# A change to a kernel

A Trainium2 kernel in raw Bass. Each change is traced through the code before it is run; then its result is given, and at the end why.

## The inputs

From the reference program:

~~~python
D_MODEL = 1024
BATCH = 1
SEQ = 512
DEPTH = 1
DEC_BATCH = 8
DEC_SEQ = 16
PAST_LEN = 512
CHUNK = 64
QBLOCK = 128
DA_HEADS = 4
DA_DV = D_MODEL // 2 // DA_HEADS
DA_DH = DA_DV // 2
DA_QK = DA_HEADS * 2 * DA_DH
DA_WIDTH = DA_HEADS * DA_DV
GDN_HEADS = 4
GDN_DV = D_MODEL // 2 // GDN_HEADS
GDN_DK = GDN_DV
GDN_WIDTH = GDN_HEADS * GDN_DV
GDN_QKV = GDN_HEADS * (2 * GDN_DK + GDN_DV)
CONV_W = 4
IN_COLS = 2 * DA_QK + DA_WIDTH + GDN_QKV + 2 * GDN_HEADS + GDN_WIDTH
MIX_WIDTH = DA_WIDTH + GDN_WIDTH
X_HEADS = 4
X_DH = D_MODEL // X_HEADS
N_MEM = 256
N_GROUPS = 4
E_PER_GROUP = 8
N_EXPERTS = N_GROUPS * E_PER_GROUP
TOP_K = 2
D_EXPERT = 256
NORM_EPS = 1e-6
NEG_INF = -1e30
kernel_name = 'hybrid_diffattn_gdn_hmoe_stream_step'
~~~

The reference program's inputs, by name, type and shape:

~~~text
x_prompt: float32 [1, 512, 1024]
x_sample: float32 [8, 16, 1024]
cache_diff_k: float32 [1, 8, 512, 4, 128]
cache_diff_v: float32 [1, 8, 512, 4, 128]
state_gdn_conv: float32 [1, 8, 3, 1536]
state_gdn: float32 [1, 8, 4, 128, 128]
cache_mem_k: float32 [1, 8, 256, 4, 256]
cache_mem_v: float32 [1, 8, 256, 4, 256]
mem_prompt: float32 [1, 256, 1024]
g_mix: float32 [1, 1024]
w_in: float32 [1, 1024, 3592]
lam_q1: float32 [1, 64]
lam_k1: float32 [1, 64]
lam_q2: float32 [1, 64]
lam_k2: float32 [1, 64]
g_subln: float32 [1, 128]
conv_w: float32 [1, 4, 1536]
a_log: float32 [1, 4]
dt_bias: float32 [1, 4]
g_gdn_out: float32 [1, 128]
w_out: float32 [1, 1024, 1024]
g_cross: float32 [1, 1024]
g_mem: float32 [1, 1024]
w_ck: float32 [1, 1024, 1024]
w_cv: float32 [1, 1024, 1024]
w_cq: float32 [1, 1024, 1024]
w_co: float32 [1, 1024, 1024]
g_ffn: float32 [1, 1024]
w_grp: float32 [1, 1024, 4]
b_grp: float32 [1, 4]
w_rt: float32 [1, 1024, 32]
b_rt: float32 [1, 32]
w_gate: float32 [1, 32, 1024, 256]
w_up: float32 [1, 32, 1024, 256]
w_down: float32 [1, 32, 256, 1024]
g_final: float32 [1024]
~~~

## The kernel

This version passes the check below. Parts that the changes do not touch are left out, as marked.

~~~python
from contextlib import ExitStack
import numpy as np
import concourse.bass as bass
from concourse import mybir
F32 = mybir.dt.float32
U32 = mybir.dt.uint32
ALU = mybir.AluOpType
ACT = mybir.ActivationFunctionType
AX = mybir.AxisListType
P = 128
D = 1024
KC = D // P
NT = 5
NTP = 4
SEQ = 512
NB = 8
TB = 16
H = 4
# ... lines 19 to 32 left out
GW = 3 + SEQ + NB * (TB + 3)
GS = 3 + SEQ
# ... lines 35 to 87 left out
    def arm(self, eng):
        for sem, n, _ in self.groups:
            eng.sem_inc(sem, 2 * n)
    def __getitem__(self, name):
        return self.groups[self.of[name][0]][0]
    def after(self, it, name):
        i, k = self.of[name]
        n = self.groups[i][1]
        return it * n + (k + 1 + 2 * n)
    def step(self, name):
        i, k = self.of[name]
        group = self.groups[i]
        assert group[2] % group[1] == k, (name, k, group)
        group[2] += 1
        return group[0]
def weight_jobs():
    own = lambda what: [(what, t, 0) for t in range(NT)]
    wide = lambda what, n: [(what, m, c) for m in range(n) for c in range(2)]
    project = (
        [("dq", m, c) for m in range(4) for c in range(2)] + own("dk") + own("dv")
        + [("conv", m, c) for m in range(12) for c in range(2)] + [("gab", 0, c) for c in range(2)] + own("gz")
    )
    mix = [("mix", t, n) for n in range(2) for t in range(NTP)] + [("mix", NTP, n) for n in range(2)]
    memory = [("mk", t, n) for n in range(2) for t in range(2)] + [("mv", t, n) for n in range(2) for t in range(2)]
    return {"project": project, "mix": mix, "memory": memory, "cq": wide("cq", KC),
            "co": [("co", t, n) for n in range(2) for t in range(NTP)] + [("co", NTP, n) for n in range(2)]}
JOBS = weight_jobs()
ORDER = [job for group in ("project", "mix", "memory", "cq", "co") for job in JOBS[group]]
JOB_BANK = [7 if job[0] == "mix" and job[1] < NTP else n % (2 if job[0] in ("conv", "gz", "gab") else 4)
# ... lines 117 to 127 left out
LAST_OF = {job[0]: n for n, job in enumerate(ORDER)}
UNIT = {}
for _n, _u in enumerate(
    ["dq", "dk", "dv", "conv0", "conv1", "conv2", "gz"] + [f"da{b}" for b in range(NB)]
# ... lines 132 to 145 left out
GDN_PE = ("tokqk cum gcum chq chk kk kq Mt tokv sq2 sq2t x1 sq4 sq4t x2 sq8 x3 "
# ... lines 147 to 150 left out
def build_encoder_step(nc, a):
    ctx = ExitStack()
    with ctx:
# ... lines 154 to 162 left out
        act_a = sb("act_a", [P, KC, NT * P])
# ... lines 164 to 166 left out
        gz = sb("gz", [P, NT, 512])
# ... lines 168 to 175 left out
        def C(name, h=None):
            at, n = CONST_AT[name]
            v = const[:, at:at + n]
            return v if h is None else v.unsqueeze(1).to_broadcast([P, h, n])
# ... lines 180 to 190 left out
        bank = [ctx.enter_context(nc.psum_tensor(f"bank{i}", [P, 512], F32)) for i in range(8)]
# ... lines 192 to 200 left out
        s_job = sem("jobs_computed")
# ... lines 202 to 209 left out
        def all_taken(eng, last):
            for e in ("act", "dve"):
                if TAKEN[e][last]:
                    eng.wait_ge(s_taken[e], TAKEN[e][last])
# ... lines 214 to 255 left out
        def norm_dve_out(dve, k, t, gain, dst):
            for i, ab in enumerate("ab"):
                dve.wait_ge(n_pe[k][f"tr{t}{ab}"], n_pe[k].after(0, f"tr{t}{ab}"))
                o = dst[:, 4 * i:4 * i + 4, t * P:(t + 1) * P]
                g = gain[:, 4 * i:4 * i + 4].unsqueeze(2).to_broadcast([P, 4, P])
# ... lines 261 to 292 left out
        def run_jobs(pe, names, src, between=None, only=None, chunks=range(KC)):
            at = -1
            for n, job in enumerate(ORDER):
# ... lines 296 to 311 left out
                for c in chunks:
# ... lines 313 to 321 left out
                    else:
                        w = co_chunk(jb, c) if what == "co" else slot(unit)[:, c, :]
                        mm = nc.tensor.matmul(out[:, :], src[:, c, ja * P:(ja + 1) * P], w, start=c == 0, stop=c == KC - 1)
                        if c == KC - 1:
                            mm.then_inc(s_job, 1)
                    if between is not None:
                        between(at, c)
                if what in ("dq", "conv", "cq", "gab") and chunks[-1] == KC - 1:
                    mm.then_inc(s_job, 1)
        gabT = act_b[0:8, 4480:4480 + NT * P]
        gab = bank[3][:, 0:8 * NT]
        def take_jobs(me, eng, names, dst, between=None, only=None):
            at = -1
            for n, job in enumerate(ORDER):
# ... lines 336 to 340 left out
                eng.wait_ge(s_job, n + 1)
                for i, (o, b, scale) in enumerate(dst(job, bank[JOB_BANK[n]])):
                    if me == "dve" and job[0] in ("mix", "co"):
                        ins = nc.vector.tensor_tensor(o, b, o, ALU.add)
                    elif me == "act":
                        ins = nc.scalar.mul(o, b, scale) if scale != 1.0 else nc.scalar.copy(o, b)
# ... lines 347 to 351 left out
        def project_dst(job, b):
# ... lines 353 to 364 left out
            return [({"dk": dk_tok, "dv": dv, "gz": gz}[what][:, ja, :], b[:, :], 1.0)]
# ... lines 366 to 371 left out
        def load_weight(eng, name, src, cols):
# ... lines 373 to 376 left out
            if n - 2 in LAST_JOB:
                eng.wait_ge(s_job, LAST_JOB[n - 2] + 1)
# ... lines 379 to 386 left out
        nexp_a = little(4)
        glog = little(4 * NT)
        beta = little(4 * NT)
        tz, te = little(4 * NT), little(4 * NT)
# ... lines 391 to 393 left out
        p_dve = steps("prep_dve", "lam0 lam1 nlam sign sign2 gsub hist kT0 kT1 kT2 kT3 kT4 na z az "
# ... lines 395 to 411 left out
        def prep_dve_a(dve):
            p_dve.arm(dve)
# ... lines 414 to 416 left out
            nc.vector.tensor_tensor(l4[:, :, 0, :], l4[:, :, 0, :], l4[:, :, 1, :], ALU.mult).then_inc(p_dve.step("lam0"), 1)
            dve.wait_ge(p_dve["lam0"], p_dve.after(0, "lam0"))
            nc.vector.tensor_reduce(lamp, l4[:, :, 0, :], AX.X, ALU.add).then_inc(p_dve.step("lam1"), 1)
            dve.wait_ge(p_act["lam"], p_act.after(0, "lam"))
            nc.vector.scalar_tensor_tensor(nlam, lame[:, 1:2], -LAM_INIT, lame[:, 0:1], ALU.add, ALU.subtract).then_inc(p_dve.step("nlam"), 1)
            dve.wait_ge(p_dve["nlam"], p_dve.after(0, "nlam"))
            nc.vector.tensor_tensor(row_sign, C("map1"), nlam, ALU.mult).then_inc(p_dve.step("sign"), 1)
            dve.wait_ge(p_dve["sign"], p_dve.after(0, "sign"))
            nc.vector.tensor_tensor(row_sign, row_sign, C("map0"), ALU.add).then_inc(p_dve.step("sign2"), 1)
            nc.vector.tensor_scalar(gdn_g[:, 0:128], gdn_g[:, 0:128], 1.0 - LAM_INIT, None, ALU.mult).then_inc(p_dve.step("gsub"), 1)
# ... lines 427 to 430 left out
            ins.then_inc(p_dve.step("hist"), 1)
        def prep_act_a(act):
            p_act.arm(act)
            act.wait_ge(p_dve["lam1"], p_dve.after(0, "lam1"))
            nc.scalar.activation(lame, lamp, ACT.Exp).then_inc(p_act.step("lam"), 1)
            nc.scalar.activation(nexp_a, alog, ACT.Exp).then_inc(p_act.step("ea"), 1)
# ... lines 437 to 439 left out
            pe.wait_ge(s_hist, 16)
            pe.wait_ge(n_dve["mix"][f"ev{NT - 1}b"], n_dve["mix"].after(0, f"ev{NT - 1}b"))
            for m in range(12):
                mm = nc.tensor.transpose(bank[7][:, 24 * m:24 * m + 24], hist[:, m * P:(m + 1) * P], ident[0:24, 0:24])
            mm.then_inc(p_pe.step("hist"), 1)
        def prep_pe_b(pe):
            for t in range(NT):
                pe.wait_ge(taken(ORDER.index(("dk", t, 0))), taken_count(ORDER.index(("dk", t, 0))))
                if t >= 2:
                    pe.wait_ge(p_dve[f"kT{t - 2}"], p_dve.after(0, f"kT{t - 2}"))
                else:
                    pe.wait_ge(n_dve["mix"][f"ev{NT - 1}b"], n_dve["mix"].after(0, f"ev{NT - 1}b"))
                for h in range(H):
                    mm = nc.tensor.transpose(quarters(bank[4 + t % 2])[:, h, :], dk_tok[:, t, h * P:(h + 1) * P], ident)
                mm.then_inc(p_pe.step(f"kT{t}"), 1)
        def tails_pe(pe):
            pe.wait_ge(d_act["p1"], d_act.after(UN - 1, "p1"))
            all_taken(pe, LAST_OF["gab"])
            for t in range(NT):
                mm = nc.tensor.transpose(gab[:, 8 * t:8 * t + 8], gabT[:, t * P:(t + 1) * P], ident[0:8, 0:8])
            mm.then_inc(p_pe.step("gab"), 1)
            pe.wait_ge(c_pool["tail1"], c_pool.after(11, "tail1"))
            pe.wait_ge(d_act["aT"], d_act.after(UN - 1, "aT"))
            for g in range(3):
                if g == 2:
                    pe.wait_ge(p_dve["tt0"], p_dve.after(0, "tt0"))
                for i in range(4):
                    mm = nc.tensor.transpose(bank[4 + g % 2][0:27, i * P:(i + 1) * P], tails[:, 4 * g + i, :], ident)
                mm.then_inc(p_pe.step(f"tt{g}"), 1)
        def turn_k_dve(dve):
# ... lines 470 to 476 stand in the diff
            dve.wait_ge(p_pe["gab"], p_pe.after(0, "gab"))
            g3 = gab.rearrange("p (t c) -> p t c", t=NT)
            def wide(v):
                return v.unsqueeze(1).to_broadcast([P, NT, 4])
            v3 = lambda v: v.rearrange("p (t c) -> p t c", t=NT)
# ... lines 482 to 487 stand in the diff
            dve.wait_ge(p_act["l"], p_act.after(0, "l"))
            nc.vector.tensor_scalar(tz, tz, 0.0, None, ALU.max).then_inc(p_dve.step("sp0"), 1)
# ... lines 490 to 496 stand in the diff
            nc.vector.reciprocal(beta, beta).then_inc(p_dve.step("b2"), 1)
        def prep_act_b(act):
            act.wait_ge(p_pe["gab"], p_pe.after(0, "gab"))
            act.wait_ge(p_dve["az"], p_dve.after(0, "az"))
            nc.scalar.activation(te, te, ACT.Exp, scale=-1.0).then_inc(p_act.step("e"), 1)
            act.wait_ge(p_act["e"], p_act.after(0, "e"))
            nc.scalar.activation(te, te, ACT.Ln, bias=C("ones")[:, 0:1]).then_inc(p_act.step("l"), 1)
            nc.scalar.activation(beta.rearrange("p (t c) -> p t c", t=NT),
                                            gab.rearrange("p (t c) -> p t c", t=NT)[:, :, 4:8], ACT.Exp, scale=-1.0).then_inc(p_act.step("eb"), 1)
        NY = GW - 3
        c_mul = steps("conv_products", "m0 m1 m2 m3")
        c_pool = steps("conv_pool", "tail0 tail1 y1 y2 y3")
        c_act = steps("conv_silu", "silu0 silu3 silu6 silu9 gz")
        taps = scr[:, :, :].rearrange("p a b -> p (a b)")[:, 0:4 * NY].rearrange("p (j c) -> p j c", j=CONV)
        def conv_act_one(act, m):
            for jb in range(2):
                n = ORDER.index(("conv", m, jb))
                act.wait_ge(taken(n), taken_count(n))
            if m == 0:
                c_mul.arm(act)
                act.wait_ge(p_dve["hist"], p_dve.after(0, "hist"))
                act.wait_ge(p_pool["zero"], p_pool.after(0, "zero"))
                act.wait_ge(n_pe["mix"][f"tr{NT - 1}b"], n_pe["mix"].after(0, f"tr{NT - 1}b"))
            act.wait_ge(c_pool["y3"], c_pool.after(m - 1, "y3"))
            for j in range(CONV):
                nc.scalar.mul(taps[:, j, :], cv[:, m, j:j + NY], convw[:, m, j:j + 1]).then_inc(c_mul.step(f"m{j}"), 1)
        def conv_pool_one(pool, m):
            for jb in range(2):
                n = ORDER.index(("conv", m, jb))
                pool.wait_ge(taken(n), taken_count(n))
# ... lines 527 to 534 left out
        def gate_act(act):
            act.wait_ge(taken(LAST_OF["gz"]), taken_count(LAST_OF["gz"]))
            act.wait_ge(taken(LAST_OF["gz"] - 1), taken_count(LAST_OF["gz"] - 1))
            nc.scalar.activation(gz[:, :, :], gz[:, :, :], ACT.Silu).then_inc(c_act.step("gz"), 1)
        UN = NTP * H
        da_out = spare[0].rearrange("p (h t) -> p h t", h=H)
        moved = steps("da_outputs", "moved")
# ... lines 542 to 551 left out
        o_act = steps("da_out_act", "sq mix")
# ... lines 553 to 555 left out
        def b4(v):
            return v.unsqueeze(2).to_broadcast([P, 4, P])
        def h4(v):
            return v.rearrange("p (h c) -> p h c", h=4)
        def beside(u):
            if u < 12:
                return [ORDER.index(("conv", u, jb)) for jb in range(2)]
            return [ORDER.index(("gab", 0, c)) for c in range(2)] if u == 12 else [ORDER.index(("gz", u - 13, 0))]
        def da_pe(pe):
            d_pe.arm(pe)
            o_pe.arm(pe)
            for u in range(UN + 2):
                t, h = divmod(u, H)
                q = u % 2
                if u < UN:
                    if u == 0:
                        all_taken(pe, LAST_OF["dv"])
                        pe.wait_ge(p_dve["kT4"], p_dve.after(0, "kT4"))
# ... lines 574 to 580 left out
                run_jobs(pe, ("conv", "gz", "gab"), act_a, None, beside(u)[:1])
# ... lines 582 to 591 left out
                run_jobs(pe, ("conv", "gz", "gab"), act_a, None, beside(u)[1:])
                if u < UN:
                    pe.wait_ge(d_act["aT"], d_act.after(u, "aT"))
                    if h == 0 and t >= 2:
                        pe.wait_ge(o_act["mix"], o_act.after(t - 2, "mix"))
# ... lines 597 to 600 left out
        def da_dve(dve):
            d_dve.arm(dve)
            o_dve.arm(dve)
            for u in range(UN + 2):
# ... lines 605 to 616 left out
                if h == 0 and t >= 1:
                    head_norm_dve(dve, o_dve, o_act, o_pool, t - 1, bank[6 + (t - 1) % 2], gdn_g[:, 0:128], osq, on)
# ... lines 619 to 628 left out
                take_jobs("dve", dve, ("conv", "gz", "gab"), project_dst, None, beside(u))
        def head_norm_dve(dve, s, s_act, s_pool, t, b, gain, osq, on, part=None):
# ... lines 631 to 633 left out
            if part != 0:
# ... lines 635 to 637 left out
                nc.vector.tensor_tensor(h4(on), h4(on), gain.unsqueeze(1).to_broadcast([P, 4, P]), ALU.mult).then_inc(s.step("og"), 1)
# ... lines 639 to 643 left out
        def da_act(act):
            d_act.arm(act)
            o_act.arm(act)
            c_act.arm(act)
            for u in range(UN + 2):
                t, h = divmod(u, H)
                q = u % 2
                n = P * (t + 1)
                if u < UN:
                    act.wait_ge(d_dve["mx"], d_dve.after(u, "mx"))
                    if u >= 2:
                        act.wait_ge(d_pe["tr"], d_pe.after(u - 2, "tr"))
                    for m in range(2):
                        nc.scalar.activation(prob[q][:, m, 0:n], bank[2 + m][:, 0:n], ACT.Exp, bias=nmax[q][:, m:m + 1],
                                             accum_out=psum_p[q][:, m:m + 1]).then_inc(d_act.step(f"p{m}"), 1)
                if 1 <= u <= 12:
                    conv_act_one(act, u - 1)
                take_jobs("act", act, ("conv", "gz", "gab"), project_dst, None, beside(u)[:1])
                if h == 0 and t >= 1:
                    act.wait_ge(o_pe["oT"], o_pe.after(t - 1, "oT"))
                    nc.scalar.copy(da_out[:, :, (t - 1) * P:t * P], quarters(bank[6 + (t - 1) % 2])).then_inc(o_act.step("mix"), 1)
                if u < UN:
                    act.wait_ge(d_pe["tr"], d_pe.after(u, "tr"))
                    if u >= 2:
                        act.wait_ge(d_pe["pv"], d_pe.after(u - 2, "pv"))
                    nc.scalar.copy(aT[q][:, 0:n], bank[4 + q][:, 0:n]).then_inc(d_act.step("aT"), 1)
                take_jobs("act", act, ("conv", "gz", "gab"), project_dst, None, beside(u)[1:])
                if u < UN and h == H - 1:
                    act.wait_ge(d_pe["pv"], d_pe.after(u, "pv"))
                    nc.scalar.activation(osq, bank[6 + t % 2][:, :], ACT.Square).then_inc(o_act.step("sq"), 1)
                if u >= 4 and (u - 4) % 3 == 0 and u <= 13:
                    m = u - 4
# ... lines 676 to 685 stand in the diff
            pool.wait_ge(p_dve["hist"], p_dve.after(0, "hist"))
            pool.wait_ge(p_pool["zero"], p_pool.after(0, "zero"))
            for u in range(UN + 2):
                if u % H == 0 and u >= H:
                    head_norm_pool(pool, o_pool, o_dve, u // H - 1)
                if 1 <= u <= 12:
                    conv_pool_one(pool, u - 1)
        STAGES = 8
        sq_ = spare[1][:, 0:512].rearrange("p (h t) -> p h t", h=H)
        sk_ = spare[1][:, 512:1024].rearrange("p (h t) -> p h t", h=H)
        sv_ = spare[1][:, 1024:1536]
        s_aT = spare[1][:, 1536:1536 + 336]
        s_q = spare[0][:, 0:256].rearrange("p (c r) -> p c r", r=32)
        s_P, s_sn, s_cm = spare[0][:, 256:896], spare[0][:, 896:1024], spare[0][:, 1024:1088]
        s_o = spare[0][:, 1088:1344]
        s_KT = act_b[:, 0:2048]
        da_oT = act_b[:, 4608:5120].rearrange("p (h t) -> p h t", h=H)
        s_mx, s_sum = little(4), little(4)
        das_pe = steps("da_stream_pe", "f0 f1 f2 f3 sc pT pv oT")
        das_dve = steps("da_stream_dve", "q f1 f3 sn mx mx2 mxm sum r c cm pT")
        das_act = steps("da_stream_act", "f0 f2 p pn pv o")
        das_copy = steps("da_stream_sample", "q k v zq za")
        def kv_slot(first_unit, k, cross):
            w = W[:, (first_unit + k) % 2, 0:4096]
            n = 2 if cross else 4
            return (w[:, 0:2048].rearrange("p (m c) -> p m c", m=n), w[:, 2048:4096].rearrange("p (m c) -> p m c", m=n))
        def streams_sync(sp, first_unit, ck, cvv, s_pe, part=None):
            def one(b, k):
                if isinstance(b, int):
                    sp.wait_ge(s_job, LAST_JOB[first_unit + b - 2] + 1)
                else:
                    sp.wait_ge(s_pe["pv"], s_pe.after(b - 2, "pv"))
                kk, vv = kv_slot(first_unit, k, ck.shape[4] != 128)
                def src(c):
                    v = c[0][b] if isinstance(b, int) else c[0][bass.ds(b, 1)].rearrange("o t h c -> (o t) h c")
# ... lines 721 to 770 left out
        def das_act_stage(act, b, stage):
            if stage in (0, 2):
                act.wait_ge(das_pe[f"f{stage}"], das_pe.after(b, f"f{stage}"))
                nc.scalar.copy(s_KT[:, 512 * stage:512 * stage + 512], bank[6][:, :]).then_inc(das_act.step(f"f{stage}"), 1)
# ... lines 775 to 780 left out
            elif stage == 6:
                act.wait_ge(das_pe["pv"], das_pe.after(b, "pv"))
                nc.scalar.copy(s_o[:, 0:P], bank[6][:, 0:P]).then_inc(das_act.step("pv"), 1)
            elif stage == 7:
                act.wait_ge(das_pe["oT"], das_pe.after(b, "oT"))
                nc.scalar.copy(da_oT[:, :, bass.ds(b * TB, TB)],
# ... lines 787 to 789 left out
                dve.wait_ge(das_pe["sc"], das_pe.after(b - 1, "sc"))
                nc.vector.tensor_copy(s_q[0:64, 0:4, 0:16], sq_[0:64, :, bass.ds(b * TB, TB)])
                nc.vector.tensor_copy(s_q[64:128, 0:4, 16:32], sq_[64:128, :, bass.ds(b * TB, TB)]).then_inc(das_dve.step("q"), 1)
            elif stage in (1, 3):
                dve.wait_ge(das_pe[f"f{stage}"], das_pe.after(b, f"f{stage}"))
                nc.vector.tensor_copy(s_KT[:, 512 * stage:512 * stage + 512], bank[6][:, :]).then_inc(das_dve.step(f"f{stage}"), 1)
            elif stage == 4:
                dve.wait_ge(das_pe["sc"], das_pe.after(b, "sc"))
                w = C("stream_off")[:, bass.ds(b * P, P)]
                nc.vector.tensor_tensor(s_sn, bank[6][:, 0:P], w, ALU.add).then_inc(das_dve.step("sn"), 1)
                nc.vector.tensor_reduce(s_mx[:, 1:2], bank[7][:, :], AX.X, ALU.max).then_inc(das_dve.step("mx"), 1)
                dve.wait_ge(das_dve["mx"], das_dve.after(b, "mx"))
                nc.vector.tensor_reduce(s_mx[:, 2:3], s_sn, AX.X, ALU.max).then_inc(das_dve.step("mx2"), 1)
                dve.wait_ge(das_dve["mx2"], das_dve.after(b, "mx2"))
                nc.vector.scalar_tensor_tensor(s_mx[:, 0:1], s_mx[:, 1:2], s_mx[:, 2:3], C("minus_one"),
                                               ALU.max, ALU.mult).then_inc(das_dve.step("mxm"), 1)
            elif stage == 5:
                dve.wait_ge(das_act["pn"], das_act.after(b, "pn"))
                nc.vector.tensor_tensor(s_sum[:, 2:3], s_sum[:, 0:1], s_sum[:, 1:2], ALU.add).then_inc(das_dve.step("sum"), 1)
                dve.wait_ge(das_dve["sum"], das_dve.after(b, "sum"))
                nc.vector.reciprocal(s_sum[:, 3:4], s_sum[:, 2:3]).then_inc(das_dve.step("r"), 1)
                dve.wait_ge(das_dve["r"], das_dve.after(b, "r"))
                nc.vector.tensor_tensor(s_sum[:, 2:3], s_sum[:, 3:4], row_sign, ALU.mult).then_inc(das_dve.step("c"), 1)
                dve.wait_ge(das_dve["c"], das_dve.after(b, "c"))
                nc.vector.tensor_scalar(s_cm, C("pick"), s_sum[:, 2:3], None, ALU.mult).then_inc(das_dve.step("cm"), 1)
            elif stage == 6:
                dve.wait_ge(das_pe["pT"], das_pe.after(b, "pT"))
                nc.vector.tensor_copy(s_aT[:, 0:320], bank[7][:, 0:320]).then_inc(das_dve.step("pT"), 1)
        def das_start(dve):
            das_dve.arm(dve)
            das_copy.arm(dve)
# ... lines 821 to 826 stand in the diff
            dve.wait_ge(das_copy["za"], das_copy.after(0, "za"))
        t_pe = steps("da_s_pe", "turn oT")
        t_act = steps("da_s_act", "sq mix")
        t_dve = steps("da_s_dve", "ss on og")
        t_pool = steps("da_s_pool", "ms rn")
        t_on, t_sq = spare[0][:, 1344:1856], spare[1][:, 0:512]
        def das_out_pe(pe, i):
            if i == 0:
                t_pe.arm(pe)
                pe.wait_ge(das_act["o"], das_act.after(NB - 1, "o"))
                for h in range(H):
                    mm = nc.tensor.transpose(quarters(bank[6])[:, h, :], da_oT[:, h, :], ident)
                mm.then_inc(t_pe.step("turn"), 1)
            elif i == 4:
                pe.wait_ge(t_dve["og"], t_dve.after(0, "og"))
                for h in range(H):
                    mm = nc.tensor.transpose(quarters(bank[6])[:, h, :], t_on[:, h * P:(h + 1) * P], ident)
                mm.then_inc(t_pe.step("oT"), 1)
        def das_out_act(act, i):
            if i == 0:
                t_act.arm(act)
                act.wait_ge(t_pe["turn"], t_pe.after(0, "turn"))
                nc.scalar.activation(t_sq, bank[6][:, :], ACT.Square).then_inc(t_act.step("sq"), 1)
            elif i == 4:
                act.wait_ge(t_pe["oT"], t_pe.after(0, "oT"))
                nc.scalar.copy(act_a[:, 0:4, SEQ:], quarters(bank[6])).then_inc(t_act.step("mix"), 1)
        def das_out_dve(dve, i):
            if i == 1:
                t_dve.arm(dve)
                head_norm_dve(dve, t_dve, t_act, t_pool, 0, bank[6], gdn_g[:, 0:128], t_sq, t_on, 0)
            elif i == 3:
                head_norm_dve(dve, t_dve, t_act, t_pool, 0, bank[6], gdn_g[:, 0:128], t_sq, t_on, 1)
        g_act, g_pe, g_dve, g_pool = (steps("gdn_" + e, n) for e, n in
                                      (("act", GDN_ACT), ("pe", GDN_PE), ("dve", GDN_DVE), ("pool", GDN_POOL)))
        gs_act, gs_pe, gs_dve, gs_pool = (steps("gdn_s_" + e, n) for e, n in (
            ("act", "sq0 sq1 EG eg qT D DT Mt M2 M2t M4 M4t M8 w osq | mix"),
            ("pe", "tokqk cum gcum chq chk kk kq Mt tokv sq2 sq2t x1 sq4 sq4t x2 sq8 x3 w | oT"),
            ("dve", "gb gB ss ssq gc S qk0 qk1 SD SU kT SDb L M X0 vb be kbg X1 kl ktail X2 AT X3 qd | oss oms on og oz"),
            ("pool", GDN_POOL)))
        staged = steps("gdn_staged", "tile")
# ... lines 867 to 897 left out
        def mix_out_dve(dve):
            x_add.arm(dve)
            all_taken(dve, MIX_JOBS[-1])
# ... lines 901 to 906 left out
        def gdn_pe_tile(pe, t, sample, side, before):
            s, sa, sd = (gs_pe, gs_act, gs_dve) if sample else (g_pe, g_act, g_dve)
# ... lines 909 to 933 left out
            if before:
                gdn_pe_out(pe, g_pe, g_dve, at - 1)
            for i in range(4):
                mm = nc.tensor.transpose(quarters(bank[2])[:, i, :], stage[:, 8 + i, :], ident)
            mm.then_inc(s.step("tokv"), 1)
# ... lines 939 to 975 left out
        def gdn_pe_prompt(pe):
            g_pe.arm(pe)
            das_pe.arm(pe)
            def tile(t, before):
# ... lines 980 to 987 left out
                mm.then_inc(g_pe.step("vn"), 1)
# ... lines 989 to 993 left out
                mm.then_inc(g_pe.step("o"), 1)
                mul4(pe, bank[3], ktail, vnew).then_inc(g_pe.step("s"), 1)
# ... lines 996 to 998 left out
        def gdn_pe_sample(pe):
            gs_pe.arm(pe)
            gh_pe.arm(pe)
            def side(i):
# ... lines 1003 to 1008 left out
                run_jobs(pe, ("mix",), act_a, None, [MIX_JOBS[k // 2]], range(4 * (k % 2), 4 * (k % 2) + 4))
# ... lines 1010 to 1030 left out
        def tile_cols(t):
            return bass.ds(t * P, P) if not isinstance(t, int) else slice(t * P, t * P + P)
        def gdn_act_out(act, s, sp_, t, dst):
            act.wait_ge(sp_["oT"], sp_.after(t, "oT"))
            nc.scalar.copy(dst, quarters(bank[3])).then_inc(s.step("mix"), 1)
        def gdn_act_tile(act, t, sample, side, before):
            s, sp_, sd = (gs_act, gs_pe, gs_dve) if sample else (g_act, g_pe, g_dve)
# ... lines 1038 to 1047 left out
            nc.scalar.copy(qT, bank[0][:, :]).then_inc(s.step("qT"), 1)
# ... lines 1049 to 1054 left out
            nc.scalar.copy(Mt, bank[5][:, :]).then_inc(s.step("Mt"), 1)
            for n in ("sq2", "sq4"):
                act.wait_ge(sp_[n], sp_.after(t, n))
                nc.scalar.copy(M2 if n == "sq2" else M, bank[0][:, :]).then_inc(s.step("M2" if n == "sq2" else "M4"), 1)
                act.wait_ge(sp_[n + "t"], sp_.after(t, n + "t"))
                nc.scalar.copy(M2t if n == "sq2" else Mt, bank[1][:, :]).then_inc(s.step("M2t" if n == "sq2" else "M4t"), 1)
                if n == "sq2" and before:
                    at = NTP if sample else t
                    gdn_act_out(act, g_act, g_pe, at - 1, act_a[:, 4:8, tile_cols(at - 1)])
                side(4 if n == "sq2" else 5)
            act.wait_ge(sp_["sq8"], sp_.after(t, "sq8"))
            nc.scalar.copy(M2, bank[0][:, :]).then_inc(s.step("M8"), 1)
# ... lines 1067 to 1069 left out
            if not sample:
                for l in range(3):
                    act.wait_ge(sp_[f"T{l}"], sp_.after(t, f"T{l}"))
                    nc.scalar.copy(T_, bank[0][:, :]).then_inc(s.step(f"T{l}"), 1)
# ... lines 1074 to 1077 left out
            nc.scalar.copy(wTn, bank[0][:, :]).then_inc(s.step("w"), 1)
            if sample:
                for i in BESIDE[BESIDE.index(15):]:
                    side(i)
                act.wait_ge(gh_pe["o"], gh_pe.after(H - 1, "o"))
            else:
                side(14)
                side(15)
                act.wait_ge(sp_["o"], sp_.after(t, "o"))
            nc.scalar.activation(gsq, bank[2][:, :], ACT.Square).then_inc(s.step("osq"), 1)
        def gdn_act(act):
            g_act.arm(act)
            das_act.arm(act)
            gs_act.arm(act)
            def tile(t, before):
                gdn_act_tile(act, t, False, lambda i: das_act_stage(act, 2 * t + i // STAGES, i % STAGES), before)
            tile(0, False)
            with act.Fori(1, NTP) as t:
                tile(t, True)
            def side(i):
                if i not in BESIDE:
                    return
                das_out_act(act, i)
                k = BESIDE.index(i)
                if k % 2:
                    take_jobs("act", act, ("mix",), rest_dst, None, [MIX_JOBS[k // 2]])
            gdn_act_tile(act, 0, True, side, True)
            gdn_act_out(act, gs_act, gs_pe, 0, act_a[:, 4:8, SEQ:])
        def gdn_pool(pool):
            g_pool.arm(pool)
# ... lines 1108 to 1114 stand in the diff
                nc.gpsimd.tensor_tensor(rqk, rqk, C("minus_half"), ALU.pow).then_inc(s.step("rn"), 1)
# ... lines 1116 to 1121 stand in the diff
            take_tile(0)
            norms(g_pool, g_dve, 0)
            take_tile(1)
            with pool.Fori(1, NTP - 1) as t:
                norms(g_pool, g_dve, t)
                out_norm(g_pool, g_dve, t - 1)
                take_tile(t + 1)
            norms(g_pool, g_dve, NTP - 1)
            out_norm(g_pool, g_dve, NTP - 2)
            pool.wait_ge(g_pe["tokv"], g_pe.after(NTP - 1, "tokv"))
            for i in range(3):
                src = cv[:, 4 * i:4 * i + 4, GS:GW].rearrange("p m (b c) -> p m b c", b=NB)[:, :, :, 0:TB]
                ins = nc.gpsimd.tensor_copy(stage[:, 4 * i:4 * i + 4, :].rearrange("p m (b c) -> p m b c", b=NB), src)
            ins.then_inc(staged.step("tile"), 1)
            norms(gs_pool, gs_dve, 0)
            out_norm(g_pool, g_dve, NTP - 1)
            t_pool.arm(pool)
            head_norm_pool(pool, t_pool, t_dve, 0)
            out_norm(gs_pool, gs_dve, 0)
        def gdn_dve_out(dve, t, sample, part):
            s, sa, spo = (gs_dve, gs_act, gs_pool) if sample else (g_dve, g_act, g_pool)
            tt = nc.vector.tensor_tensor
            if part == 0:
                dve.wait_ge(sa["osq"], sa.after(t, "osq"))
                nc.vector.tensor_reduce(goss, h4(gsq), AX.X, ALU.add).then_inc(s.step("oss"), 1)
                dve.wait_ge(s["oss"], s.after(t, "oss"))
                nc.vector.tensor_scalar(goss, goss, 1.0 / P, EPS, ALU.mult, ALU.add).then_inc(s.step("oms"), 1)
            elif part == 1:
                dve.wait_ge(spo["orn"], spo.after(t, "orn"))
                tt(h4(gon), quarters(bank[2]), b4(goss), ALU.mult).then_inc(s.step("on"), 1)
            elif part == 2:
                dve.wait_ge(s["on"], s.after(t, "on"))
                tt(h4(gon), h4(gon), gdn_g[:, 128:256].unsqueeze(1).to_broadcast([P, 4, P]), ALU.mult).then_inc(s.step("og"), 1)
            else:
                dve.wait_ge(s["og"], s.after(t, "og"))
                gate = gz[:, NT - 1, :] if sample else gz[:, bass.ds(t, 1), :].rearrange("p o c -> p (o c)")
                tt(gon, gon, gate, ALU.mult).then_inc(s.step("oz"), 1)
        def gdn_dve_tile(dve, t, sample, side, before):
            s, sp_, sa, spo = (gs_dve, gs_pe, gs_act, gs_pool) if sample else (g_dve, g_pe, g_act, g_pool)
# ... lines 1161 to 1165 left out
            nc.vector.tensor_copy(g_t, glog[:, gcols]).then_inc(s.step("gb"), 1)
# ... lines 1167 to 1208 left out
            dve.wait_ge(sp_["tokv"], sp_.after(t, "tokv"))
# ... lines 1210 to 1259 left out
        def gdn_dve_states(dve):
# ... lines 1261 to 1266 left out
            def over(v, h):
                return h4(v)[:, h, :].unsqueeze(1).to_broadcast([P, NB, P])
# ... lines 1269 to 1276 left out
            for h in range(H):
# ... lines 1278 to 1281 left out
                tt(vM, over(vnew, h), C("stream_row").unsqueeze(2).to_broadcast([P, NB, P]), ALU.mult).then_inc(gh_dve.step("vM"), 1)
# ... lines 1283 to 1285 left out
                last = h4(EG)[:, h, TB - 1:P:TB].unsqueeze(2).to_broadcast([P, NB, P])
# ... lines 1287 to 1317 left out
        def mem_turn_pe(pe):
            m_pe.arm(pe)
            all_taken(pe, LAST_OF["mk"])
# ... lines 1321 to 1337 left out
        xP = [gz[:, 2 * i:2 * i + 2, :].rearrange("p a b -> p (a b)") for i in range(2)]
# ... lines 1339 to 1341 left out
        def xp_pe(pe):
            x_pe.arm(pe)
            all_taken(pe, LAST_OF["cq"])
# ... lines 1345 to 1378 left out
        def xp_dve(dve):
            x_dve.arm(dve)
            for u in range(NTP + 1):
                v = u - 1
                if u >= 1:
# ... lines 1384 to 1387 left out
                    nc.vector.tensor_tensor(pp, pp, xsum[v % 2].unsqueeze(2).to_broadcast([P, H, MEM]), ALU.mult).then_inc(x_dve.step("pn"), 1)
# ... lines 1389 to 1396 left out
                if u >= 1:
                    dve.wait_ge(x_pe["pv1"], x_pe.after(v, "pv1"))
                    nc.vector.tensor_copy(act_a[:, 4:8, v * P:(v + 1) * P], quarters(bank[7])).then_inc(x_dve.step("o1"), 1)
        def xp_act(act):
            x_act.arm(act)
            for u in range(NTP + 1):
                v = u - 1
                if u >= 1:
                    act.wait_ge(x_pe["tr0"], x_pe.after(v, "tr0"))
                    nc.scalar.copy(xPT[v % 2][:, 0:512], bank[4][:, :]).then_inc(x_act.step("T0"), 1)
# ... lines 1407 to 1414 left out
                if u >= 1:
                    act.wait_ge(x_pe["pv0"], x_pe.after(v, "pv0"))
                    nc.scalar.copy(act_a[:, 0:4, v * P:(v + 1) * P], quarters(bank[6])).then_inc(x_act.step("o0"), 1)
# ... lines 1418 to 1466 left out
        def xs_act_stage(act, b, stage):
            if stage in (0, 2):
                act.wait_ge(xs_pe[f"f{stage}"], xs_pe.after(b, f"f{stage}"))
                nc.scalar.copy(c_KT[:, 2 * stage:2 * stage + 2, :],
# ... lines 1471 to 1474 left out
            elif stage == 6:
                act.wait_ge(xs_pe["pv"], xs_pe.after(b, "pv"))
                nc.scalar.copy(c_o, bank[7][:, 0:MEM]).then_inc(xs_act.step("pv"), 1)
            elif stage == 7:
                act.wait_ge(xs_pe["oT"], xs_pe.after(b, "oT"))
                src = bank[6][:, 0:2 * P].rearrange("p (e h t) -> p e h t", e=2, h=H)
                dst = act_a[:, :, SEQ + b * TB:SEQ + (b + 1) * TB].rearrange("p (h e) t -> p e h t", h=H)
                for e in range(2):
                    ins = nc.scalar.copy(dst[:, e, :, :], src[:, e, :, 0:TB])
                ins.then_inc(xs_act.step("o"), 1)
        def xs_dve_stage(dve, b, stage):
            if stage == 0:
                dve.wait_ge(xs_pe["sc"], xs_pe.after(b - 1, "sc"))
                nc.vector.tensor_copy(c_q[:, :, 0:TB], xq[:, :, SEQ + b * TB:SEQ + (b + 1) * TB]).then_inc(xs_dve.step("q"), 1)
# ... lines 1489 to 1575 left out
        def ffn_turn_dve(dve, t, half="ab"):
# ... lines 1577 to 1579 left out
            for ab in half:
                i = "ab".index(ab)
                dve.wait_ge(n_pe["ffn"][f"tr{t}{ab}"], n_pe["ffn"].after(0, f"tr{t}{ab}"))
                g = gains[:, 3, 4 * i:4 * i + 4].unsqueeze(2).to_broadcast([P, 4, P])
                dst = act_a[:, 4 * i:4 * i + 4, t * P:(t + 1) * P] if t < NTP else sample_act[:, 4 * i:4 * i + 4, :]
                nc.vector.tensor_tensor(dst, quarters(bank[4 + i]), g,
                                        ALU.mult).then_inc(s.step(f"ev{t}{ab}"), 1)
        def logits_prompt_pe(pe):
# ... lines 1588 to 1593 left out
            for c in range(KC):
                for b in range(2):
                    mm = nc.tensor.matmul(bank[1][64 * b:64 * b + 64, 0:2 * P], w_route[:, c, :], act_a[:, c, 2 * P * b:2 * P * b + 2 * P],
# ... lines 1597 to 1645 left out
        def route_prompt_act(act):
            r_act.arm(act)
            act.wait_ge(r_pe["lgp"], r_pe.after(0, "lgp"))
            nc.scalar.copy(lgT, bank[1][:, 0:2 * P]).then_inc(r_act.step("lgp"), 1)
        def route_act(act):
            act.wait_ge(r_pe["lgs"], r_pe.after(0, "lgs"))
            nc.scalar.copy(lgT_s, bank[3][0:64, 0:P]).then_inc(r_act.step("lgs"), 1)
# ... lines 1653 to 1657 left out
        def route_pick_dve(dve, z, T, n):
            tt, ts, red = nc.vector.tensor_tensor, nc.vector.tensor_scalar, nc.vector.tensor_reduce
            stt = nc.vector.scalar_tensor_tensor
            def step(name):
                return r_dve.step(name + z), 1
            def after(name):
                dve.wait_ge(r_dve[name + z], r_dve.after(0, name + z))
            def over(v, m):
                return v[:, T].unsqueeze(2).to_broadcast([P, n, m])
            def row(v, m):
                return v.unsqueeze(1).to_broadcast([P, n, m])
# ... lines 1669 to 1691 left out
            tt(oh_all[:, :, T, :], C("iota32").unsqueeze(1).unsqueeze(1).to_broadcast([P, 2, n, NE]),
               top_at[:, T, 0:2].rearrange("p t k -> p k t").unsqueeze(3).to_broadcast([P, 2, n, NE]), ALU.is_equal).then_inc(*step("oh"))
# ... lines 1694 to 1696 left out
        def first_in_dve(dve, T, n):
            of = first_in.rearrange("p (k t) a n -> p k t a n", k=2)
            pt = C("pair_token").rearrange("p (k t a) -> p k t a", k=2, t=NT)
            for v in range(2):
                ins = nc.vector.tensor_tensor(of[:, :, T, v, :], oh_all[:, :, T, :],
                                              pt[:, :, T, v].unsqueeze(3).to_broadcast([P, 2, n, NE]), ALU.mult)
            return ins
        def place_dve(dve, z, T, n, part="ba"):
# ... lines 1705 to 1707 left out
            if "b" in part:
                tt(dd_all[:, :, T, :], oh_all[:, :, T, :], upto.unsqueeze(1).to_broadcast([P, 2, n, NE]), ALU.mult).then_inc(r_dve.step("dsel" + z), 1)
# ... lines 1710 to 1714 left out
            tt(at_place.rearrange("p (k t) s -> p k t s", k=2)[:, :, T, :], C("place").unsqueeze(1).unsqueeze(1).to_broadcast([P, 2, n, CAP]),
               by(sel).unsqueeze(3).to_broadcast([P, 2, n, CAP]), ALU.is_equal).then_inc(r_dve.step("ap" + z), 1)
        def route_prompt_dve(dve):
# ... lines 1718 to 1725 left out
            scale = rstd["ffn"][:, 0:NTP].rearrange("p (b j) -> p b j", b=2).unsqueeze(3).to_broadcast([P, 2, 2, 36])
            tt(lgp, got, scale, ALU.mult).then_inc(r_dve.step("lgm"), 1)
            dve.wait_ge(r_dve["lgm"], r_dve.after(0, "lgm"))
            tt(lg[:, 0:NTP, :], lg[:, 0:NTP, :], b_route.unsqueeze(1).to_broadcast([P, NTP, 36]), ALU.add).then_inc(r_dve.step("lgp"), 1)
# ... lines 1730 to 1757 left out
        def route_blocks_dve(dve):
# ... lines 1759 to 1762 left out
            tt(capq, cnt.unsqueeze(2).to_broadcast([P, NE, nc_]), C("capacities").unsqueeze(1).to_broadcast([P, NE, nc_]), ALU.is_gt).then_inc(r_dve.step("capq"), 1)
# ... lines 1764 to 1770 left out
            tt(cmp_, C("more").unsqueeze(2).to_broadcast([P, NMORE, NE]), ends.unsqueeze(1).to_broadcast([P, NMORE, NE]), ALU.is_ge).then_inc(r_dve.step("cmp"), 1)
# ... lines 1772 to 1777 left out
        def route_rounds_dve(dve):
            tt, ts, red = nc.vector.tensor_tensor, nc.vector.tensor_scalar, nc.vector.tensor_reduce
            dsum = dd_.rearrange("p (i n) -> p i n", n=NE)
            tt(cmp2, ends[:, NE - 1:NE].to_broadcast([P, MAXMORE // 2]), C("more")[:, 0:MAXMORE:2], ALU.is_gt).then_inc(r_dve.step("cmp2"), 1)
# ... lines 1782 to 1789 left out
            base = starts.unsqueeze(1).to_broadcast([P, NT, NE])
# ... lines 1791 to 1800 left out
        def route_places_dve(dve):
# ... lines 1802 to 1804 left out
            tt(off, osel.unsqueeze(2).to_broadcast([P, 2 * NT, NMORE]), C("more_slot0").unsqueeze(1).to_broadcast([P, 2 * NT, NMORE]),
# ... lines 1806 to 1815 left out
            tt(at_place, C("place").unsqueeze(1).to_broadcast([P, 2 * NT, CAP]), place.unsqueeze(2).to_broadcast([P, 2 * NT, CAP]), ALU.is_equal)
            pt2 = C("pair_token").rearrange("p (i a) -> p i a", a=2)
            for v in range(2):
                ins = tt(more_in[:, :, v, :], in_more, pt2[:, :, v].unsqueeze(2).to_broadcast([P, 2 * NT, NMORE]), ALU.mult)
# ... lines 1820 to 1869 left out
        a_flat = act_a[:, :, :].rearrange("p c t -> p (c t)")
# ... lines 1871 to 1878 left out
        down_at = [gz[:, 0:4, :].rearrange("p t c -> p (t c)"), scr[:, 0:2, :].rearrange("p t c -> p (t c)"), W[:, 0, 4096:], W[:, 1, 4096:]]
# ... lines 1880 to 1896 left out
        def moe_sync(sp):
            def of(name, e):
                return a[name][0][e] if isinstance(e, int) else a[name][0][bass.ds(e, 1)].rearrange("o r c -> (o r) c")
# ... lines 1900 to 1929 left out
            sp.wait_ge(s_job, CO_JOBS[-2] + 1)
            for e in range(2, 4):
                load_down(e, e, None)
            sp.wait_ge(s_job, CO_JOBS[-1] + 1)
# ... lines 1934 to 2030 left out
        def moe_act(act):
            e_act.arm(act)
            def turned(j, k):
                act.wait_ge(e_pe["tr"], e_pe.after(j, "tr"))
                act.wait_ge(e_pe["gu"], e_pe.after(j - 2, "gu"))
                nc.scalar.copy(xgT[k].rearrange("p i h s -> p (i h s)"), bank[k][:, :]).then_inc(e_act.step("xt"), 1)
# ... lines 2037 to 2196 left out
        def _(sp):
# ... lines 2198 to 2211 left out
            load_weight(sp, "gz", w_in, slice(3080, 3592))
# ... lines 2213 to 2247 left out
            all_taken(sp, LAST_OF["mv"])
            store(sp, a["new_mem_k_p"][0, 0].rearrange("(t p) h c -> p t (h c)", p=P), mk_tok)
            store(sp, a["new_mem_v_p"][0, 0].rearrange("(t p) h c -> p t (h c)", p=P), mv)
            w_co = a["w_co"][0].rearrange("(c p) n -> p c n", p=P)
            for i in range(2):
                sp.dma_start(spare[i].rearrange("p (c n) -> p c n", n=512), w_co[:, 4 * i:4 * i + 4, cols(0)]).then_inc(s_co[0], 16)
            streams_sync(sp, UNIT["x0"], a["cache_mem_k"], a["cache_mem_v"], xs_pe, 0)
            sp.wait_ge(x_dve["o1"], x_dve.after(NTP - 1, "o1"))
            sp.wait_ge(x_pe["pv1"], x_pe.after(NTP - 1, "pv1"))
            sp.wait_ge(s_out, n_out[0])
            sp.dma_start(conv[:, 0:4096].rearrange("p (c n) -> p c n", n=512), w_co[:, :, cols(1)]).then_inc(s_co[1], 16)
            streams_sync(sp, UNIT["x0"], a["cache_mem_k"], a["cache_mem_v"], xs_pe, 1)
            moe_sync(sp)
            final_sync(sp)
            sp.wait_ge(s_out, n_out[0])
            sp.wait_ge(s_tails, 32)
        @block.tensor
        def _(pe):
            pe.wait_ge(s_ident, 16)
            for t in range(NTP):
                norm_pe_tile(pe, "mix", t)
            pe.wait_ge(n_dve["mix"][f"ev{NTP - 1}b"], n_dve["mix"].after(0, f"ev{NTP - 1}b"))
            run_jobs(pe, ("dq",), act_a, None, [0], range(0, 4))
            norm_pe_tile(pe, "mix", NTP)
            run_jobs(pe, ("dq",), act_a, None, [0], range(4, KC))
            pe.wait_ge(n_dve["mix"][f"ev{NT - 1}b"], n_dve["mix"].after(0, f"ev{NT - 1}b"))
            run_jobs(pe, ("dq", "dk", "dv"), act_a, None, range(1, LAST_OF["dv"] + 1))
            pe.wait_ge(s_small, N_SMALL)
            prep_pe_a(pe)
            prep_pe_b(pe)
            da_pe(pe)
            tails_pe(pe)
            pe.wait_ge(o_act["mix"], o_act.after(NTP - 1, "mix"))
            pe.wait_ge(das_copy["za"], das_copy.after(0, "za"))
            gdn_pe_prompt(pe)
            gdn_pe_sample(pe)
            pe.wait_ge(gs_act["mix"], gs_act.after(0, "mix"))
            run_jobs(pe, ("mix",), act_a, None, [MIX_JOBS[-1] + 1, MIX_JOBS[-1] + 2])
            for t in range(2):
                norm_pe_tile(pe, "mem", t)
            pe.wait_ge(n_dve["mem"]["ev1b"], n_dve["mem"].after(0, "ev1b"))
            for i in range(len(MEM_JOBS)):
                run_jobs(pe, ("mk", "mv"), mem_act, None, MEM_JOBS[i:i + 1])
                if i < NT:
                    norm_pe_tile(pe, "cross", i)
            mem_turn_pe(pe)
            pe.wait_ge(n_dve["cross"][f"ev{NT - 1}b"], n_dve["cross"].after(0, f"ev{NT - 1}b"))
            run_jobs(pe, ("cq",), act_a)
            xp_pe(pe)
            pe.wait_ge(x_act["o0"], x_act.after(NTP - 1, "o0"))
            pe.wait_ge(x_dve["o1"], x_dve.after(NTP - 1, "o1"))
            xs_pe.arm(pe)
            for i, n in enumerate(CO_JOBS):
                def between(job, c):
                    for stage in X_STAGES[c]:
                        xs_pe_stage(pe, i, i % 2, stage)
                if i < NB:
                    run_jobs(pe, ("co",), act_a, between, [n])
                    if i >= 5:
                        ffn_turn_pe(pe, i - 5)
            first, last = CO_JOBS[NB:]
            run_jobs(pe, ("co",), act_a, None, [first], range(0, 2))
            ffn_turn_pe(pe, NTP - 1)
            run_jobs(pe, ("co",), act_a, None, [first], range(2, 6))
            logits_prompt_pe(pe)
            run_jobs(pe, ("co",), act_a, None, [first], range(6, 8))
            run_jobs(pe, ("co",), act_a, None, [last], range(0, 1))
            logits_prompt_turn_pe(pe)
            run_jobs(pe, ("co",), act_a, None, [last], range(1, 3))
            ffn_turn_pe(pe, NT - 1, "a")
            run_jobs(pe, ("co",), act_a, None, [last], range(3, 5))
            logits_sample_pe(pe, "a")
            run_jobs(pe, ("co",), act_a, None, [last], range(5, 7))
            count_prompt_pe(pe)
            run_jobs(pe, ("co",), act_a, None, [last], range(7, 8))
# ... lines 2323 to 2329 left out
        def _(act):
            for t in range(NT):
                norm_act_tile(act, "mix", t, x_tile(t), s_x[t], 16)
# ... lines 2333 to 2337 left out
            act.wait_ge(p_dve["tt2"], p_dve.after(0, "tt2"))
# ... lines 2339 to 2344 left out
            act.wait_ge(c_act["gz"], c_act.after(0, "gz"))
# ... lines 2346 to 2373 left out
        def _(dve):
            dve.wait_ge(s_gain, 16)
            norm_dve(dve, "mix", x_tile, gains[:, 0, :], act_a)
# ... lines 2377 to 2381 left out
            prep_dve_b(dve)
# ... lines 2383 to 2385 left out
            dve.wait_ge(c_act["gz"], c_act.after(0, "gz"))
# ... lines 2387 to 2395 left out
            for i in range(len(MEM_JOBS)):
# ... lines 2397 to 2399 left out
                if i < NT:
                    norm_dve_out(dve, "cross", i, gains[:, 2, :], act_a)
# ... lines 2402 to 2436 left out
                norm_pool_tile(pool, "mix", t)
# ... lines 2438 to 2448 left out
OUTPUTS = [
    ("y_prompt", (1, SEQ, D)), ("y_sample", (NB, TB, D)),
    ("new_diff_k_p", (1, 1, SEQ, H, 128)), ("new_diff_v_p", (1, 1, SEQ, H, 128)),
# ... lines 2452 to 2477 left out
~~~

## The check

Each version is built for the chip and then run in the instruction-level simulator with its race detector on. The run must end, and the outputs must be finite and agree with the reference within bounds. A version can fail by a data race, a semaphore race, a deadlock, NaN or inf, wrong values, a read of memory that it has not written, or a refusal by the build. The simulator fills memory that was never written with NaN and refuses most reads of bytes that still belong to an earlier tile.

## Change 1, to the kernel above

~~~diff
--- before.py
+++ after.py
@@ -470,7 +470,7 @@
             for t in range(NT):
                 dve.wait_ge(p_pe[f"kT{t}"], p_pe.after(0, f"kT{t}"))
                 nc.vector.tensor_copy(dk[:, :, t * P:(t + 1) * P], quarters(bank[4 + t % 2])).then_inc(p_dve.step(f"kT{t}"), 1)
-        def prep_dve_b(dve):
+        def gates_dve(dve):
             dve.wait_ge(p_act["ea"], p_act.after(0, "ea"))
             nc.vector.tensor_scalar(nexp_a, nexp_a, -1.0, None, ALU.mult).then_inc(p_dve.step("na"), 1)
             dve.wait_ge(p_dve["na"], p_dve.after(0, "na"))
@@ -482,6 +482,8 @@
             nc.vector.tensor_tensor(v3(tz), g3[:, :, 0:4], wide(dtb), ALU.add).then_inc(p_dve.step("z"), 1)
             dve.wait_ge(p_dve["z"], p_dve.after(0, "z"))
             nc.vector.scalar_tensor_tensor(te, tz, -1.0, tz, ALU.mult, ALU.max).then_inc(p_dve.step("az"), 1)
+        def prep_dve_b(dve):
+            v3 = lambda v: v.rearrange("p (t c) -> p t c", t=NT)
             for g in range(3):
                 dve.wait_ge(p_pe[f"tt{g}"], p_pe.after(0, f"tt{g}"))
                 nc.vector.tensor_copy(tails_tok[:, g * 512:(g + 1) * 512], bank[4 + g % 2][0:27, :]).then_inc(p_dve.step(f"tt{g}"), 1)
@@ -490,7 +492,7 @@
             dve.wait_ge(p_dve["sp0"], p_dve.after(0, "sp0"))
             nc.vector.tensor_tensor(tz, tz, te, ALU.add).then_inc(p_dve.step("sp1"), 1)
             dve.wait_ge(p_dve["sp1"], p_dve.after(0, "sp1"))
-            nc.vector.tensor_tensor(v3(glog), v3(tz), wide(nexp_a), ALU.mult).then_inc(p_dve.step("g"), 1)
+            nc.vector.tensor_tensor(v3(glog), v3(tz), nexp_a.unsqueeze(1).to_broadcast([P, NT, 4]), ALU.mult).then_inc(p_dve.step("g"), 1)
             dve.wait_ge(p_act["eb"], p_act.after(0, "eb"))
             nc.vector.tensor_scalar(beta, beta, 1.0, None, ALU.add).then_inc(p_dve.step("b1"), 1)
             dve.wait_ge(p_dve["b1"], p_dve.after(0, "b1"))
@@ -676,10 +678,6 @@
                     act.wait_ge(c_pool["y3"], c_pool.after(m + 2, "y3"))
                     nc.scalar.activation(cv[:, m:m + 3, 0:NY], cv[:, m:m + 3, 0:NY], ACT.Silu).then_inc(c_act.step(f"silu{m}"), 1)
             gate_act(act)
-            act.wait_ge(s_job, len(JOBS["project"]))
-            act.wait_ge(o_act["mix"], o_act.after(NTP - 1, "mix"))
-            moved.arm(act)
-            nc.scalar.copy(act_a[:, 0:4, 0:SEQ], da_out).then_inc(moved.step("moved"), 1)
         def da_pool(pool):
             o_pool.arm(pool)
             c_pool.arm(pool)
@@ -821,6 +819,7 @@
             nc.vector.tensor_copy(sq_, dq[:, :, SEQ:]).then_inc(das_copy.step("q"), 1)
             nc.vector.tensor_copy(sk_, dk[:, :, SEQ:]).then_inc(das_copy.step("k"), 1)
             nc.vector.tensor_copy(sv_, dv[:, 4, :]).then_inc(das_copy.step("v"), 1)
+            gates_dve(dve)
             dve.wait_ge(moved["moved"], moved.after(0, "moved"))
             nc.vector.memset(s_q, 0.0).then_inc(das_copy.step("zq"), 1)
             nc.vector.memset(s_aT[:, 320:336], 0.0).then_inc(das_copy.step("za"), 1)
@@ -1108,7 +1107,8 @@
             gs_pool.arm(pool)
             staged.arm(pool)
             def take_tile(t):
-                pool.wait_ge(g_pe["tokv"], g_pe.after(t - 1, "tokv"))
+                if not isinstance(t, int) or t > 0:
+                    pool.wait_ge(g_pe["tokv"], g_pe.after(t - 1, "tokv"))
                 nc.gpsimd.tensor_copy(stage[:, :, :], cv[:, :, tile_cols(t)]).then_inc(staged.step("tile"), 1)
             def norms(s, sd, t):
                 pool.wait_ge(sd["ssq"], sd.after(t, "ssq"))
@@ -1116,6 +1116,10 @@
             def out_norm(s, sd, t):
                 pool.wait_ge(sd["oms"], sd.after(t, "oms"))
                 nc.gpsimd.tensor_tensor(goss, goss, C("minus_half")[:, 0:4], ALU.pow).then_inc(s.step("orn"), 1)
+            pool.wait_ge(s_job, len(JOBS["project"]))
+            pool.wait_ge(o_act["mix"], o_act.after(NTP - 1, "mix"))
+            moved.arm(pool)
+            nc.gpsimd.tensor_copy(act_a[:, 0:4, 0:SEQ], da_out).then_inc(moved.step("moved"), 1)
             pool.wait_ge(c_act["silu9"], c_act.after(0, "silu9"))
             pool.wait_ge(d_pe["pv"], d_pe.after(UN - 1, "pv"))
             pool.wait_ge(das_copy["v"], das_copy.after(0, "v"))
~~~

### Trace

1. Hunks in order.
 - H1 and H2 split `prep_dve_b`. `gates_dve` takes `na`, `z`, `az` (nexp_a, tz, te; reads `gab` in bank 3). `prep_dve_b` keeps tt0–tt2 and sp0 to b2, with a new local `v3`.
 - H3 replaces `wide(nexp_a)` by an inline broadcast.
 - H4 removes two waits, `moved.arm(act)` and the copy to `act_a[:, 0:4, 0:SEQ]` from `da_act`.
 - H5 calls `gates_dve(dve)` in `das_start`, after the `v` copy and before the wait on `moved`.
 - H6 drops the `tokv` wait in `take_tile` when t is the int 0.
 - H7 puts the two waits, the arm and the copy on the pool queue in `gdn_pool`.

2. Names after the split. The rest of `prep_dve_b` uses `tails_tok`, `tz`, `te`, `glog`, `beta`, `nexp_a` and `v3`. `v3` is redefined there. `wide` and `g3` are used only in the gate half. `nexp_a.unsqueeze(1).to_broadcast([P, NT, 4])` is exactly what `wide(nexp_a)` returned: shape [128,5,4]. `gates_dve` and `moved` are both resolved when the functions are called, after every definition. No name is lost.

3. Does `steps.step` still see its order? The printed list runs "... kT4 na z az", and `step` asserts `group[2] % group[1] == k`. The calls must therefore be kT0..kT4, then na, z, az, then the tt steps. With `das_start` called before `prep_dve_b` the order is as before. With `das_start` called after it, the first tt step would trip the assertion where they share a group, and Vector would wait for `p_act["l"]` while Act waits for `p_dve["az"]`. The call site of `das_start` lies in left-out lines near 2377–2385, so the printed lines do not decide it. What they do show is that `prep_dve_b(dve)` stands alone in the Vector block, and that gates placed ahead of the `moved` wait are useful only if `das_start` comes first. No printed line contradicts that order.

4. Does Vector hang in `das_start`? Before the `moved` wait it now waits for `p_act["ea"]` (issued in `prep_act_a`) and `p_pe["gab"]`. PE's `gab` needs `d_act["p1"]` of unit 15 and `all_taken(pe, LAST_OF["gab"])`. `gab` jobs are taken at u=12 inside the `da_*` loops, which have been passed by then. PE needs nothing of `das_copy` before `tails_pe`; its `das_copy["za"]` wait comes after. Then `moved` needs the pool queue: `da_pool` ends, `s_job` reaches the project count (PE's `da_pe`), and `o_act["mix"]` comes from Act at u=16. None of these waits on Vector's gates. The pool's `das_copy["v"]` wait stands after the moved copy, and `v` is issued before the gates. There is no cycle.

5. The other side of tails: PE's tt2 waits for `p_dve["tt0"]`, which Vector gives in `prep_dve_b`. PE's tt0 needs `c_pool["tail1"]` of m=11 and `d_act["aT"]` of unit 15, both inside the da phase. Act then waits for `p_dve["tt2"]`, which precedes Vector's wait for `p_act["l"]`. Whichever side of that wait `prep_act_b` falls on, `az` is already given. This closes with `act.wait_ge(p_dve["az"], ...)`.

6. `moved` counts. One name, n=1: the arm adds 2, the copy adds 1, and `after(0)` = 0+0+1+2 = 3. Arm and step now both sit on the pool queue, and no arm remains on Act. The waiter in `das_start` asks for 3, which only the finished copy supplies. There is one incrementing engine, as before.

7. `o_act` counts as seen by the pool: names "sq mix", one group, n=2, so `after(3, "mix")` = 6+2+4 = 12. Act arms 4, then adds sq, mix four times in turn: sq at u=3,7,11,15 and mix at u=4,8,12,16. The twelfth count is the last mix. This wait therefore covers all four writes of `da_out`.

8. Is the pool's write to `act_a[:, 0:4, 0:512]` ordered after PE's reads? Jobs conv, gab and gz read `act_a` as the stationary or moving operand. ORDER runs conv, then two gab, then five gz, and `beside` gives them at u=0..11, 12 and 13..17, the same order. Each job increments `s_job` on its last matmul, so the full project count means all reads are done. PE's matmuls complete in program order, as the Trainium skill says in the page on TensorE. Later readers are the mix jobs: PE waits for `das_copy["za"]`, which Vector issues after the `moved` wait. The pair is ordered by `dve.wait_ge(moved["moved"], moved.after(0, "moved"))`.

9. The pool's read of `da_out` (all of spare[0], 4×512 columns) against overwriters. `memset(s_q)` waits for `moved`. `s_P`, `s_sn`, `s_cm` and `s_o` come after `das_pe` steps, hence after `za`. Is the operand legal? It is SBUF to SBUF, fp32, partitions in dim 0, and the pool queue already uses `tensor_copy`. No PSUM is touched, which matters as the skill's PSUM page keeps GpSimd out.

10. Waits Act lost. Its `s_job` wait and its wait on its own mix guarded only the removed copy, among printed lines. PE itself waits for `o_act["mix"]` before rewriting bank 6. Act's later `act_a` writes go to chunks 4:8 after `g_pe["oT"]`, and PE reaches that after its project jobs and `za`.

11. Bank 3. Vector's gate read and Act's `eb` read: Act waits for `az`, which follows `z` (the only gate instruction reading `gab`) through `dve.wait_ge(p_dve["z"], ...)`. PE's transposes into it ended with `p_pe["gab"]`. Project jobs of that period use banks 0 and 1. Later PE writes to bank 3 come after `za`, which is now behind the gate read in Vector's queue, a tighter order than needed.

12. H6. `after(-1, "tokv")` within a group of n is n+k+1, at most the 2n of the arm, so the old wait passed as soon as PE ran `g_pe.arm(pe)`. It held the first `stage` copy until after PE's `za` wait. Is anything on `stage` left open? The source `cv` is final at `silu9` = columns of m 9..11, and earlier silus precede it on Act. Readers of `stage` follow `staged`. Before it remain `d_pe["pv"]` of unit 15 and `das_copy["v"]`, which cover a shared use with probability or copy buffers. The definition of `stage` is left out, so an alias with spare or the tails cannot be tested here. Act's own first use of the tile comes behind its tt2 wait, hence behind `za` if step 3's order holds.

13. Cross-core ordering on the pool: the GPSIMD page warns that a pool instruction reading partitions another core wrote needs a wait. The moved copy and stage copy are partition-aligned and neither reads the other's output, so the warning does not bite.

14. Weighing. No printed line yields a race, a cycle or a wrong value. Arithmetic is unchanged. The riskiest new access is the pool copy into `act_a`, closed by the `s_job` and `o_act["mix"]` waits ahead of it and by `das_copy["za"]` behind it. The residual doubts are the left-out place of `das_start` (an assertion or deadlock if it is late) and the left-out home of `stage` (a data race). A pass is forecast.

Verdict before the run: it passes the check (chance of passing: 77 in 100).

### Result

The version failed with a data race.

~~~text
PsumBankConflict: PSUM bank conflict (core 0): PE WRITE(bank0) and the earlier Activation READ(bank0) both use PSUM bank 0, partitions 0-31, and nothing orders them: the earlier instruction is Activation instruction #140 and engine PE is only synchronized with Activation instructions through #139.
Prior Instruction I-4963 : ACT TensorCopy wait:S[jobs_computed]>=49 out=[dt.float32@sb_gz_set+2048:[[2560, 128], [1, 512]]] in=[dt.float32@bank0_set:[[512, 128], [1, 512]]]  update:S[jobs_taken_by_act]++1
Current Instruction I-1275 :  PE Matmult wait:S[gdn_staged]>=3 out=[dt.float32@bank0_set:[[512, 128], [1, 128]]] in=[dt.float32@sb_const_set:[[2861, 128], [1, 128]], dt.float32@sb_attn_set:[[7680, 128], [1, 128]]] start_tensor_calc=True stop_tensor_calc=True is_transpose=True tile_size=(128, 128) tile_position=(0, 0) 
~~~

## Trying a fix

The message sets PE's first GDN transpose into bank 0, waiting for `gdn_staged` >= 3, against Act #140, the copy out of bank 0 that waits for `jobs_computed` >= 49. Project has 8+5+5+24+2+5 = 49 jobs; the last is gz 4, index 48, bank 48 % 2 = 0, taken at u=17. PE knows Act only through #139, which fits the `mix` copy of u=16. Before, `moved` stood on Act after u=17, so `moved`, then `za`, ordered PE behind that copy. H4 and H7 moved it to the pool, whose `s_job` and `o_act["mix"]` waits do not cover Act's taking. Step 10 missed this. PE must wait for project results to be taken; placing that before `gdn_pe_prompt` guards the bank's writer directly and leaves the pool copy free. Vector's takes already precede `za`.

~~~diff
--- before.py
+++ after.py
@@ -2284,4 +2284,5 @@
             pe.wait_ge(o_act["mix"], o_act.after(NTP - 1, "mix"))
             pe.wait_ge(das_copy["za"], das_copy.after(0, "za"))
+            all_taken(pe, LAST_OF["gz"])
             gdn_pe_prompt(pe)
             gdn_pe_sample(pe)
~~~

`all_taken(pe, LAST_OF["gz"])` makes PE wait for the completed copy of gz 4 before any GDN write. Act reaches u=17 without needing later PE work, so no cycle arises, and later increments of the taken counts follow the counted ones on the same engine. No count or space changes. The remaining risk is a second ordering that the Act copy or the dropped `tokv` wait supplied to left-out lines; Act's only other late work, the silu of `gz`, has its own waits. Chance of passing: 82 in 100.

The patched version passed the check.

The run confirms that the added wait closes the reported conflict and that none of the checked faults remains in the simulator; the patched version was not run on a chip. It cures the fault by a real order. It keeps the `moved` copy on the pool. That Vector's takes "already precede `za`" rests on the left-out place of `das_start`. The dropped `tokv` wait was not tested alone.

## Why change 1 failed

One bank and 32-partition quadrant of PSUM may pass from one engine to another only after the first engine's access has finished. The rule comes from the message, and the Trainium skill's PSUM page says the same of two engines in one bank and quadrant. Before the change, `moved` on Act's queue, then `za`, protected these lines; a count of computed jobs does not show that a result was taken. A chip could suffer a collision error or a wrong gate tile (not run).

The trace in hindsight. Step 10 went wrong. It says the lost waits "guarded only the removed copy" and so listed the waits but not the order that the removed copy's increment carried to Vector and on to PE. Step 6 counted `moved` correctly but stopped at the count and did not ask which earlier Act instructions the old increment had stood for. Step 11 noted that project jobs use banks 0 and 1 and then followed only bank 3.

The printed code showed it: `beside(u)` puts the last `gz` job one unit after the last `o_act` mix of `da_act`, and `nc.scalar.copy(qT, bank[0][:, :])` shows that PE fills bank 0 in the tile phase. `gate_act` waits for that take, but on Act itself, and no printed wait of PE before the tile phase covers it. Step 14's "No printed line yields a race, a cycle or a wrong value" was therefore false. Its named doubts, the place of `das_start` and the home of `stage`, were not the fault reported, and the patched version passed with both left as they were. Step 10 was also wrong that Act's later `act_a` writes go to chunks 4:8: `das_out_act` and `xp_act` write chunks 0:4 as well, though that played no part in this fault.

To carry over. When an instruction that increments a semaphore moves to another engine, list every earlier access on the old queue, PSUM reads included, that the waiters had been ordered behind through that increment, and check that each one that conflicts with a later access is still ordered before it.
